# A change to a kernel

A Trainium2 kernel in Tile for eight cores. Each change is traced through the code before it is run; then its result is given, and at the end why.

## The inputs

From the reference program:

~~~python
D_MODEL = 1024
BATCH = 1
SEQ = 2048
DEPTH = 1
N_MEM = 256
HEAD_DIM = 64
SB_HEADS = 6
DSA_HEADS = 6
MEM_HEADS = 4
SB_W = SB_HEADS * HEAD_DIM
DSA_W = DSA_HEADS * HEAD_DIM
MEM_W = MEM_HEADS * HEAD_DIM
MIX_W = SB_W + DSA_W + MEM_W
KV_RANK = 128
IDX_HEADS = 8
IDX_DIM = 32
TOPK_MAX = 256
N_BUCKETS = 32
MAX_DISTANCE = 128
BLOCK_Q = 128
RMS_EPS = 1e-6
IN_SPLITS = (SB_W, SB_W, SB_W, SB_W,
             DSA_W, KV_RANK, DSA_W, IDX_HEADS * IDX_DIM, IDX_DIM, IDX_HEADS,
             MEM_W, MEM_W)
IN_COLS = sum(IN_SPLITS)
kernel_name = "hymba_sb_dsa_mem_hybrid"
_drawn_inputs = setup_float32
def setup_float32(seed: int = 0) -> dict:
    key = jax.random.key(0)
    ks = jax.random.split(key, 12)
    f32 = jnp.float32
    x = jax.random.normal(ks[0], (BATCH, SEQ, D_MODEL), f32)
    mem = jax.random.normal(ks[1], (BATCH, N_MEM, D_MODEL), f32)
    pre_norm_g = 1.0 + 0.05 * jax.random.normal(ks[2], (DEPTH, D_MODEL), f32)
    post_norm_g = 1.0 + 0.05 * jax.random.normal(ks[3], (DEPTH, D_MODEL), f32)
    w_in = jax.random.normal(ks[4], (DEPTH, D_MODEL, IN_COLS), f32) * D_MODEL ** -0.5
    w_uk = jax.random.normal(ks[5], (DEPTH, KV_RANK, DSA_HEADS, HEAD_DIM), f32) * KV_RANK ** -0.5
    w_uv = jax.random.normal(ks[6], (DEPTH, KV_RANK, DSA_HEADS, HEAD_DIM), f32) * KV_RANK ** -0.5
    kv_norm_g = 1.0 + 0.05 * jax.random.normal(ks[7], (DEPTH, KV_RANK), f32)
    w_mem_kv = jax.random.normal(ks[8], (DEPTH, D_MODEL, 2 * MEM_W), f32) * D_MODEL ** -0.5
    w_out = jax.random.normal(ks[9], (DEPTH, MIX_W, D_MODEL), f32) * MIX_W ** -0.5
    rel_bias = 0.5 * jax.random.normal(ks[10], (N_BUCKETS, DSA_HEADS), f32)
    return {"x": x, "mem": mem, "pre_norm_g": pre_norm_g, "post_norm_g": post_norm_g,
            "w_in": w_in, "w_uk": w_uk, "w_uv": w_uv, "kv_norm_g": kv_norm_g,
            "w_mem_kv": w_mem_kv, "w_out": w_out, "rel_bias": rel_bias}
def setup_float32(seed=0):
    import zlib
    import numpy as np
    out = dict(_drawn_inputs(seed))
    spreads = {}
    factors = {'kv_norm_g': 4.053}
    for name, (base, spread) in spreads.items():
        noise = np.random.default_rng([zlib.crc32(name.encode()), seed]).standard_normal(out[name].shape)
        drawn = base * np.exp(spread * noise) if base else spread * noise
        out[name] = __import__('jax').numpy.asarray(drawn.astype(out[name].dtype))
    for name, factor in factors.items():
        out[name] = (out[name] * factor).astype(out[name].dtype)
    return out
def setup_inputs():
    return {k: jnp.asarray(v).astype(jnp.bfloat16) for k, v in setup_float32(0).items()}
~~~

## The kernel

This version passes the check below. Parts that the changes do not touch are left out, as marked.

~~~python
import contextlib
import math
import numpy as np
import ml_dtypes
import concourse.bass as bass
import concourse.tile as tile
from concourse import mybir
from concourse.alu_op_type import AluOpType as A
AF = mybir.ActivationFunctionType
F32 = mybir.dt.float32
BF = mybir.dt.bfloat16
FH = mybir.dt.float16
FR = mybir.dt.float32r
PSUM = bass.MemoryType.PSUM
DRAM = bass.MemoryType.DRAM
ET = mybir.EngineType
D = 1024
S = 2048
NQ = 256
HD = 64
EPS = 1e-6
TOPK = 256
N_COARSE = 7
N_FINE = 10
C_SBQ, C_SBK, C_SBV, C_SBG = 0, 384, 768, 1152
C_DQ, C_CKV, C_DG, C_IQ, C_IK, C_IW, C_MQ, C_MG = 1536, 1920, 2048, 2432, 2688, 2720, 2728, 2984
NCOL = 3240
def input_shard_spec():
    return {"w_mem_kv": (None, None, ("core_a", "core_b", "hbm"))}
def _bucket(n):
    n = np.maximum(n, 0)
    nf = np.maximum(n, 1).astype(np.float32)
    large = 16 + (np.log(nf / np.float32(16)) / np.float32(math.log(8.0)) * np.float32(16)).astype(np.int32)
    return np.where(n < 16, n, np.minimum(large, 31))
def _consts():
    bf = ml_dtypes.bfloat16
    p = np.arange(128)
    ident = np.eye(128, dtype=np.float32)
# ... lines 39 to 65 left out
def kernel(tc, ins, outs):
# ... lines 67 to 70 left out
    carry_d = nc.inline_tensor(carry_np, "k_carry")
# ... lines 72 to 78 left out
    NT = noff[16]
    pid = nc.sync.partition_id()
    evs = [0]
    def evac(out_, in_, scale=None):
        evs[0] += 1
        if evs[0] % 2:
            if scale is None:
                return nc.vector.tensor_copy(out_, in_)
            else:
                return nc.vector.tensor_scalar(out_, in_, scale, None, A.mult)
        else:
            return nc.scalar.activation(out_, in_, AF.Copy, scale=1.0 if scale is None else scale)
    def held(on, f, *args, **kw):
        one = f(*args, **kw)
        for o in on if isinstance(on, list) else [on]:
            tc.add_manual_dep(one.ins, o.ins.name, mybir.DependencyInfo(
                mybir.DependencyClass.Sync, mybir.DependencyReason.DATA), reason="held")
        return one
    stack = contextlib.ExitStack()
    with stack:
        per = stack.enter_context(tc.tile_pool(name="per", bufs=1))
        tmp = stack.enter_context(tc.tile_pool(name="tmp", bufs=2))
        rl = stack.enter_context(tc.tile_pool(name="rl", bufs=8))
        ov = stack.enter_context(tc.tile_pool(name="ov", bufs=1))
        ps = stack.enter_context(tc.tile_pool(name="ps", bufs=1, space=PSUM))
        def bank(shape, dt, nm, b):
            return ps.tile(shape, dt, name=nm, offset=2048 * b)
        MSG = 768 + 256 + 256 + 256 + 128
        com = per.tile([128, 336], BF, name="com")
        core = per.tile([128, 1056], BF, name="core")
        Qa = per.tile([128, 6, 256], BF, name="Qa")
        msgall = per.tile([128, 8, MSG], BF, name="msgall")
        qlat = per.tile([128, 6, 256], BF, name="qlat")
        mqT = per.tile([128, 2, 256], BF, name="mqT")
        gate = per.tile([128, 8, 256], BF, name="gate")
        mix = per.tile([128, 8, 256], BF, name="mix")
        iq4 = per.tile([128, 4, 8, 16], FR, name="iq4")
        identh = per.tile([128, 128], FH, name="identh")
        Wall = per.tile([128, 16, 32], FH, name="Wall")
        Dt = per.tile([128, 6, 32], BF, name="Dt")
        ones = per.tile([128, 64], BF, name="ones")
        zer = per.tile([128, 512], BF, name="zer")
        wuv = per.tile([128, 6, 64], BF, name="wuv")
        rstd = per.tile([128, 4], F32, name="rstd")
        mhalf = per.tile([128, 1], F32, name="mhalf")
        kvg = per.tile([128, 2], F32, name="kvg")
        hl = per.tile([128, 1], F32, name="hl")
        preg = per.tile([128, 8], BF, name="preg")
        pregf = per.tile([128, 8], F32, name="pregf")
        kvgb = per.tile([128, 1], BF, name="kvgb")
        rb = per.tile([32, 6], BF, name="rb")
        rb31 = per.tile([32, 6], BF, name="rb31")
        rbd = per.tile([32, 6], BF, name="rbd")
        ss = per.tile([128, 4], F32, name="ss")
        css = per.tile([128, 2], F32, name="css")
        am = per.tile([128, 8], F32, name="am")
        ident, tri, selc = com[:, 0:128], com[:, 128:256], com[:, 256:272]
        Mq, sbm, sb01 = core[:, 0:1024], core[:, 1024:1040], core[:, 1040:1056]
        ejb = com[:, 288:336]
        o_ = [0]
        def place(nbytes):
            a = o_[0]
            o_[0] += (nbytes + 31) // 32 * 32
            return a
        O_WQ = place(32768)
        O_WK = place(14336)
        O_WI = place(4736)
        O_XKT = place(4096)
        O_XQ = place(4096)
        O_MEM = place(4096)
        O_MT = place(4096)
        O_WM = place(2048)
        O_MSG = place(3328)
        O_KT = place(1536)
        O_IK = place(1024)
        place(256)
        O_XQT = place(4096)
        O_WU = place(4096)
        O_KE = place(12288)
        O_KO = place(12288)
        O_IKA = place(8192)
        O_S = place(12288)
        O_SB = place(6144)
        O_J = place(6144)
        def ovt(shape, dt, nm, off):
            return ov.tile(shape, dt, name=nm, offset=off)
        wq = ovt([128, 8, 2048], BF, "wq", O_WQ)
        wk = ovt([128, 8, 896], BF, "wk", O_WK)
        wi_ = ovt([128, 8, 296], BF, "wi_", O_WI)
        xkT = ovt([128, 8, 256], FH, "xkT", O_XKT)
        xq = ovt([128, 2, 1024], BF, "xq", O_XQ)
        xqT = ovt([128, 8, 256], FH, "xqT", O_XQT)
        memx = ovt([128, 2, 1024], BF, "memx", O_MEM)
        mT = ovt([128, 8, 256], BF, "mT", O_MT)
        wm = ovt([128, 8, 2, 64], BF, "wm", O_WM)
        msg = ovt([128, MSG], BF, "msg", O_MSG)
        kT = ovt([128, 3, 256], BF, "kT", O_KT)
        ik = ovt([128, 256], FR, "ik", O_IK)
# ... lines 177 to 179 left out
        KE = ovt([128, 3, 2048], BF, "KE", O_KE)
        KO = ovt([128, 3, 2048], BF, "KO", O_KO)
        ikall = ovt([128, 8, 256], FR, "ikall", O_IKA)
        xk = ovt([128, 2, 1024], BF, "xk", O_S)
        jks = [ovt([128, 1024], BF, f"jk{i}", O_J + 2048 + 2048 * i) for i in range(2)]
        xns = [ovt([128, 1024], FH, f"xn{i}", O_S + 8192 + 2048 * i) for i in range(2)]
        wxk = ovt([128, 8, 128], BF, "wxk", O_S + 4096)
        wxw = ovt([128, 8, 128], BF, "wxw", O_S + 6144)
        x2 = ins["x"][0]
        wi = ins["w_in"][0].rearrange("(k p) c -> p k c", p=128)
        nc.sync.dma_start(xk[:], x2[bass.ds(pid * 256, 256), :].rearrange("(a p) d -> p a d", p=128))
        nc.sync.dma_start(com[:], com_d[:, :])
        xs = x2.rearrange("(i e) d -> i e d", e=8)
        nc.sync.dma_start(xq[:], xs[:, bass.ds(pid, 1), :].rearrange("(a p) e d -> p a (e d)", p=128))
        nc.sync.dma_start(preg[:], ins["pre_norm_g"][0].rearrange("(k p) -> p k", p=128),
                          allow_slow_non_contiguous=True)
        nc.sync.dma_start(wi_[:], wi[:, :, C_IQ:C_MQ])
        nc.sync.dma_start(KE[64:96, 0, :], carry_d[:, :])
        nc.sync.dma_start(rb[:], ins["rel_bias"][:, :])
        nc.sync.dma_start(rb31[:], ins["rel_bias"][31:32, :].partition_broadcast(32))
        oh = ovt([32, 32 * 128], BF, "oh", O_SB)
        nc.sync.dma_start(oh[:], oh_d[bass.ds(pid, 1), :, :].rearrange("a p c -> p (a c)"))
        nc.sync.dma_start(wk[:, :, 0:384], wi[:, :, C_SBK:C_SBV])
        nc.sync.dma_start(wk[:, :, 384:768], wi[:, :, C_SBV:C_SBG])
        nc.sync.dma_start(wk[:, :, 768:896], wi[:, :, C_CKV:C_DG])
        nc.sync.dma_start(memx[:], ins["mem"][0].rearrange("(a p) d -> p a d", p=128))
        nc.sync.dma_start(wm[:, :, 0, :], ins["w_mem_kv"][0].rearrange("(k p) c -> p k c", p=128))
        nc.vector.memset(mhalf[:], -0.5)
        nc.vector.memset(ones[:], 1.0)
        nc.vector.memset(zer[:], 0.0)
        nc.vector.tensor_copy(identh[:], ident)
        nc.vector.memset(Wall[:].rearrange("p g m -> p (g m)").bitcast(F32), 0.0)
        nc.vector.memset(Qa[:].rearrange("p h q -> p (h q)").bitcast(F32), 0.0)
        nc.vector.tensor_copy(hl[:], com[:, 272:273])
        nc.vector.tensor_copy(pregf[:], preg[:])
        lastn = [None, None]
        def normT(src, i0, xt):
            for a in range(2):
                jk = jks[a]
                nc.scalar.activation(jk[:], src[:, a, :], AF.Square, accum_out=ss[:, i0 + a:i0 + a + 1])
                ms = tmp.tile([128, 1], F32, tag="ms", name="ms")
                nc.vector.tensor_scalar(ms[:], ss[:, i0 + a:i0 + a + 1], 1.0 / D, EPS, A.mult, A.add)
                lastn[0] = nc.gpsimd.tensor_tensor(rstd[:, i0 + a:i0 + a + 1], ms[:], mhalf[:, 0:1], A.pow)
                xn = xns[a]
                nc.vector.tensor_scalar(xn[:], src[:, a, :], rstd[:, i0 + a:i0 + a + 1], None, A.mult)
                pt = bank([128, 8, 128], FH, "pt", 2 + a)
                for k in range(8):
                    nc.tensor.transpose(pt[:, k, :], xn[:, k * 128:(k + 1) * 128], identh[:])
                lastn[1] = nc.vector.tensor_tensor(
                    xt[:, :, a * 128:(a + 1) * 128], pt[:],
                    pregf[:].unsqueeze(2).broadcast_to([128, 8, 128]), A.mult)
        pai = [0]
        def pa(early=0):
            pai[0] += 1
            b = (pai[0] % 3, (0, 1, 4, 5, 6, 7)[pai[0] % 6])[early]
            return bank([128, 512], F32, f"pa{pai[0]}", b)
        def nb3():
            pai[0] += 1
            return pai[0] % 3
        def projT(xt, lhs, outp):
            for k in range(8):
                nc.tensor.matmul(outp, lhs(k), xt[:, k, :], start=(k == 0), stop=(k == 7))
        normT(xk, 0, xkT)
        nc.gpsimd.tensor_copy(wxk[:].rearrange("p k (c d) -> p k c d", c=4),
                              wi_[:, :, 256:288].unsqueeze(2).broadcast_to([128, 8, 4, 32]))
        pk = pa(True)
        projT(xkT, lambda k: wxk[:, k, :], pk[:, 0:256])
        e_ik = evac(ik[:], pk[:, 0:256])
        held(e_ik, nc.sync.dma_start, wq[:, :, 0:384], wi[:, :, C_SBQ:C_SBK])
        held(e_ik, nc.sync.dma_start, core[:], core_d[bass.ds(pid, 1), :, :].rearrange("a p c -> p (a c)"))
        normT(xq, 2, xqT)
        nc.gpsimd.tensor_copy(wxw[:].rearrange("p k (h q) -> p k h q", q=16),
                              wi_[:, :, 288:296].unsqueeze(3).broadcast_to([128, 8, 8, 16]))
        with tc.issue_after(lastn[0].ins):
            for T_, t, r in ((KE, 0, 96), (KE, 2, 96), (KE, 1, 64), (KO, 0, 32), (KO, 2, 32), (KO, 1, 0)):
                nc.gpsimd.memset(T_[r:r + 32, t, :].bitcast(F32), 0.0)
        with tc.issue_after(lastn[1].ins):
            for T_, t, r in ((KE, 1, 96), (KE, 2, 64), (KO, 0, 0), (KO, 1, 32), (KO, 2, 0)):
                nc.vector.tensor_copy(T_[r:r + 32, t, :], KE[64:96, 0, :])
        for i in range(2):
            pk = pa(True)
            projT(xqT, lambda k: wi_[:, k, 128 * i:128 * i + 128], pk[:, 0:256])
            pv4 = pk[:, 0:256].rearrange("p (g r q) -> p g r q", r=4, q=16)
            for hh in range(4):
                for r in range(4):
                    dst = iq4[32 * r:32 * r + 32, :, 4 * i + hh, :]
                    if i == 0:
                        nc.scalar.activation(dst, pv4[32 * hh:32 * hh + 32, :, r, :], AF.Copy)
                    else:
                        nc.vector.tensor_copy(dst, pv4[32 * hh:32 * hh + 32, :, r, :])
        nc.vector.tensor_tensor(rbd[:], rb[:], rb31[:], A.subtract)
        pk = pa(True)
        for il in range(32):
            nc.tensor.matmul(pk[:, il * 6:il * 6 + 6], oh[:, il * 128:il * 128 + 128], rbd[:], start=True, stop=True)
        nc.vector.tensor_copy(Dt[:], pk[:, 0:192].rearrange("p (i h) -> p h i", h=6))
        pk = pa(True)
        projT(xqT, lambda k: wxw[:, k, :], pk[:, 0:256])
        pkv = pk[:, 0:256].rearrange("p (b e r q) -> p b e r q", e=2, r=4, q=16)
        wv = Wall[:].rearrange("p (b e r) m -> p b e r m", e=2, r=4)
        for e in range(2):
            for b in range(2):
                nc.vector.scalar_tensor_tensor(
                    wv[:, b, e, :, 16 * e:16 * e + 16], pkv[:, b, e, :, :], 1.0 / 16.0,
                    selc.unsqueeze(1).broadcast_to([128, 4, 16]), A.mult, A.mult)
        for t in range(3):
            pk = pa(True)
            projT(xkT, lambda k: wk[:, k, 128 * t:128 * t + 128], pk[:, 0:256])
            e_kt = evac(kT[:, t, :], pk[:, 0:256])
        held(e_kt, nc.sync.dma_start, wq[:, :, 768:1152], wi[:, :, C_DQ:C_CKV])
        held(e_kt, nc.sync.dma_start, wuk[:], ins["w_uk"][0].rearrange("r h d -> r (h d)"))
        held(e_kt, nc.sync.dma_start, wuvr[:], ins["w_uv"][0].rearrange("r h d -> r (h d)"))
        held(e_kt, nc.sync.dma_start, kvgb[:], ins["kv_norm_g"][0].rearrange("(p o) -> p o", o=1),
                          allow_slow_non_contiguous=True)
        held(e_kt, nc.sync.dma_start, wq[:, :, 1536:2048], wi[:, :, C_MQ:NCOL])
        held(e_kt, nc.sync.dma_start, wq[:, :, 384:768], wi[:, :, C_SBG:C_DQ])
        held(e_kt, nc.sync.dma_start, wq[:, :, 1152:1536], wi[:, :, C_DG:C_IQ])
        with tc.collective(replica_groups=groups,
                           shared_outs=[ikall[:], KE[0:64, :, :], KO[64:128, :, :], msgall[:]], sems=4) as cc:
            s0, s1, s2, s3 = cc.sems
            n0 = cc.remote_dma_broadcast_einops(ikall[:], ik[:], remote_sem=s0, repeat="R p k -> S p R k")
            n1 = cc.remote_dma_broadcast_einops(KE[0:64, :, :], kT[0:64, :, :], remote_sem=s1,
                                                repeat="R p h k -> S p h (R k)")
            n2 = cc.remote_dma_broadcast_einops(KO[64:128, :, :], kT[64:128, :, :], remote_sem=s2,
                                                repeat="R p h k -> S p h (R k)")
            cc.wait_inc(s0, n0, acquire=[ikall[:]])
            cc.wait_inc(s1, n1, acquire=[KE[0:64, :, :]])
            cc.wait_inc(s2, n2, acquire=[KO[64:128, :, :]])
            s_t = [ovt([128, 1024], F32, "s0", O_S), ovt([128, 2048], F32, "s1", O_S + 4096)]
            sb_t = [ovt([128, 1024], BF, "sb0", O_SB), ovt([128, 2048], BF, "sb1", O_SB + 2048)]
            pdi = [0]
            def scores(qt, kc, ci):
                sps = bank([128, 512], F32, f"sps{ci}", 3)
                full = 128 * (8 * qt + 1) >= 512 * (kc + 1)
                if not full:
                    nc.tensor.matmul(sps[:], zer[:, 0:128], zer[:, 0:512], start=True, stop=False,
                                     skip_group_check=True)
                for gb in range(2):
                    rts = []
                    for r in range(4):
                        g = qt * 8 + gb * 4 + r
                        lim = min(512, 128 * (g + 1) - 512 * kc)
                        if lim <= 0:
                            continue
                        pdi[0] += 1
                        pd = bank([128, 512], F32, f"pd{pdi[0]}", 4 + pdi[0] % 4)
                        rhs = ikall[32 * r:32 * r + 32, 2 * kc:2 * kc + 2, :].rearrange("p a k -> p (a k)")
                        nc.tensor.matmul(pd[:, 0:lim], iq4[32 * r:32 * r + 32, g // 4, :, :].rearrange("p h q -> p (h q)"),
                                         rhs[:, 0:lim], start=True, stop=True, tile_position=(32 * r, 0))
                        rt = rl.tile([128, 512], FH, tag="rt", name="rt")
                        if pdi[0] % 5 in (0, 2):
                            ev = nc.vector.tensor_scalar(rt[:, 0:lim], pd[:, 0:lim], 0.0, None, A.max)
                        else:
                            ev = nc.scalar.activation(rt[:, 0:lim], pd[:, 0:lim], AF.Relu)
                        rts.append((g, r, lim, rt, ev))
                    for g, r, lim, rt, ev in rts:
                        held([x[4] for x in rts], nc.tensor.matmul, sps[32 * r:32 * r + 32, 0:lim], Wall[:, g, :], rt[:, 0:lim],
                                         start=(full and gb == 0), stop=False, skip_group_check=True,
                                         tile_position=(0, 32 * r))
                nc.vector.tensor_reduce(am[:, ci:ci + 1], sps[:], mybir.AxisListType.X, A.max,
                                        apply_absolute_value=True)
                dst = s_t[qt][:, kc * 512:kc * 512 + 512]
                kk = kc - 2 * qt
                if kk >= 0:
                    nc.vector.tensor_tensor(dst, sps[:], Mq[:, kk * 512:kk * 512 + 512], A.add)
                else:
                    nc.scalar.activation(dst, sps[:], AF.Copy)
                nc.scalar.activation(sb_t[qt][:, kc * 512:kc * 512 + 512], dst, AF.Copy)
            for ci, (qt, kc) in enumerate(((0, 0), (0, 1), (1, 0), (1, 1), (1, 2), (1, 3))):
                scores(qt, kc, ci)
            mV = msg[:, 0:768].rearrange("p (a c) -> p a c", a=2)
            mC = msg[:, 768:1024].rearrange("p (a c) -> p a c", a=2)
            mCT = msg[:, 1024:1280]
            mMT = msg[:, 1280:1536]
            for a in range(2):
                pk = pa()
                for k in range(8):
                    nc.tensor.matmul(pk[:], xkT[:, k, a * 128:(a + 1) * 128], wk[:, k, 384:896],
                                     start=(k == 0), stop=(k == 7))
                evac(mV[:, a, :], pk[:, 0:384])
                jk = jks[a]
                nc.scalar.activation(jk[:, 0:128], pk[:, 384:512], AF.Square, accum_out=css[:, a:a + 1])
                ms = tmp.tile([128, 1], F32, tag="ms", name="ms")
                nc.vector.tensor_scalar(ms[:], css[:, a:a + 1], 1.0 / 128, EPS, A.mult, A.add)
                rs = tmp.tile([128, 1], F32, tag="rs", name="rs")
                nc.gpsimd.tensor_tensor(rs[:], ms[:], mhalf[:, 0:1], A.pow)
                nc.vector.tensor_scalar(mC[:, a, :], pk[:, 384:512], rs[:], None, A.mult)
            pt = bank([128, 8, 128], BF, "ptc", nb3())
            for a in range(2):
                nc.tensor.transpose(pt[:, a, :], mC[:, a, :], ident)
            nc.vector.tensor_copy(mCT, pt[:, 0:2, :].rearrange("p a c -> p (a c)"))
            for t in range(3):
                pk = pa()
                projT(xqT, lambda k: wq[:, k, 128 * t:128 * t + 128], pk[:, 0:256])
                nc.vector.tensor_scalar(Qa[0:64, 2 * t, :], pk[0:64, 0:256], 0.125, None, A.mult)
                nc.scalar.activation(Qa[64:128, 2 * t + 1, :], pk[64:128, 0:256], AF.Copy, scale=0.125)
            for a in range(2):
                pt = bank([128, 8, 128], BF, f"ptm{a}", nb3())
                for k in range(8):
                    nc.tensor.transpose(pt[:, k, :], memx[:, a, k * 128:(k + 1) * 128], ident)
                nc.scalar.activation(mT[:, :, a * 128:(a + 1) * 128], pt[:], AF.Copy)
            nc.gpsimd.tensor_copy(wm[:, :, 1, :], wm[:, :, 0, :])
            pk = pa()
            projT(mT, lambda k: wm[:, k, :, :].rearrange("p a c -> p (a c)"), pk[:, 0:256])
            evac(mMT, pk[:, 0:256])
            pk = pa()
            for a in range(2):
                for k in range(8):
                    nc.tensor.matmul(pk[:, a * 64:a * 64 + 64], mT[:, k, a * 128:(a + 1) * 128], wm[:, k, 0, :],
                                     start=(k == 0), stop=(k == 7))
            e_msg = evac(msg[:, 1536:1664], pk[:, 0:128])
            n3 = cc.remote_dma_broadcast_einops(msgall[:], msg[:], remote_sem=s3, repeat="R p k -> S p R k")
            cc.wait_inc(s3, n3, acquire=[msgall[:]])
        def KQ(h):
            return (KE if h % 2 == 0 else KO), h // 2, 64 * (h % 2)
        def Vk(j, c0, c1):
            return msgall[:, j // 2, (j % 2) * 384 + c0:(j % 2) * 384 + c1]
        SP = ovt([128, 6, NT], BF, "SP", O_WK)
        last_sp = []
        for j in range(16):
            n, o = nn[j], noff[j]
            for t in range(3):
                u = 3 * j + t
                pz = bank([128, 2, 256], F32, f"pza{u}", 4 + u % 4)
                for e in range(2):
                    h = 2 * t + e
                    K, tt, r = KQ(h)
                    nc.tensor.matmul(pz[:, e, 0:n], K[:, tt, j * 128:(j + 1) * 128], Qa[:, h, 16 * j:256],
                                     start=(e == 0), stop=(e == 1), skip_group_check=True)
                last_sp.append(nc.scalar.activation(SP[:, 2 * t:2 * t + 2, o:o + n], pz[:, :, 0:n], AF.Softplus))
            nc.gpsimd.tensor_tensor(SP[:, :, o:o + 16], SP[:, :, o:o + 16],
                                    sb01.unsqueeze(1).broadcast_to([128, 6, 16]), A.mult)
        tc_after = contextlib.ExitStack()
        for one in last_sp[-4:]:
            tc_after.enter_context(tc.issue_after(one.ins))
        nc.vector.tensor_copy(kvg[:, 0:1], kvgb[:])
        nc.vector.tensor_scalar(kvg[:, 1:2], kvg[:, 0:1], 0.125, None, A.mult)
        nc.vector.tensor_scalar(wuv[:].rearrange("p h d -> p (h d)"), wuvr[:], kvg[:, 0:1], None, A.mult)
        pt = bank([128, 8, 128], BF, "ptu", nb3())
        for t in range(3):
            nc.tensor.transpose(pt[:, t, :], wuk[:, t * 128:(t + 1) * 128], ident)
        nc.vector.tensor_copy(wukT[:], pt[:, 0:3, :])
        for t in range(3):
            pk = pa()
            projT(xqT, lambda k: wq[:, k, 768 + 128 * t:768 + 128 * t + 128], pk[:, 0:256])
            dq = tmp.tile([128, 256], BF, tag="dq", name="dq")
            evac(dq[:], pk[:, 0:256])
            for e in range(2):
                pq = pa()
                nc.tensor.matmul(pq[:, 0:256], wukT[64 * e:64 * e + 64, t, :], dq[64 * e:64 * e + 64, :],
                                 start=True, stop=True)
                nc.vector.tensor_scalar(qlat[:, 2 * t + e, :], pq[:, 0:256], kvg[:, 1:2], None, A.mult)
        for t in range(2):
            pk = pa()
            projT(xqT, lambda k: wq[:, k, 1536 + 128 * t:1536 + 128 * t + 128], pk[:, 0:256])
            evac(mqT[:, t, :], pk[:, 0:256], scale=0.125)
        with tc_after:
            pc = bank([128, 2, 256], F32, "pc", 3)
            pos = {0: (2, 0), 2: (3, 0), 1: (0, 0), 3: (1, 0), 4: (2, 1), 5: (0, 1)}
            started = set()
            for j in range(16):
                n, o = nn[j], noff[j]
                for h in range(6):
                    c, s = pos[h]
                    held(last_sp[-4:], nc.tensor.matmul, pc[32 * c:32 * c + 32, s, 16 * j:256],
                         ejb[:, 16 - j:48 - j], SP[:, h, o:o + n],
                         start=(c not in started), stop=False, skip_group_check=True,
                         tile_position=(0, 32 * c))
                    started.add(c)
            ths = []
            for s in range(2):
                th = tmp.tile([128, 256], BF, tag="th", name="th")
                for r0, r1 in ((0, 128),) if s == 0 else ((0, 32), (64, 96)):
                    nc.scalar.activation(th[r0:r1, :], pc[r0:r1, s, :], AF.Copy, scale=hl[r0:r1, :])
                ths.append(th)
            for h in range(6):
                c, s = pos[h]
                sl = slice(32 * c, 32 * c + 32)
                nc.vector.tensor_tensor(Qa[sl, h, :], pc[sl, s, :], ths[s][sl, :], A.subtract)
            sm = per.tile([128, 64], F32, name="sm")
            sc = iter(range(64))
            def col():
                i = next(sc)
                return sm[:, i:i + 1]
            L = [1024, 2048]
            junk = [ovt([128, 1024], BF, "junk0", O_J), ovt([128, 2048], BF, "junk1", O_J + 2048)]
            sh_t = [ovt([128, 1024], FH, "sh0", O_SB), ovt([128, 2048], FH, "sh1", O_SB + 2048)]
            W, mid, cnt, stp, hw, rhw, nb, midf = [[col() for _ in range(2)] for _ in range(8)]
            for q in range(2):
                a0, a1 = (0, 2) if q == 0 else (2, 6)
                nc.vector.tensor_reduce(W[q], am[:, a0:a1], mybir.AxisListType.X, A.max)
                nc.vector.tensor_scalar(W[q], W[q], 1.0001, 1e-20, A.mult, A.add)
                nc.vector.memset(mid[q], 0.0)
                nc.vector.memset(midf[q], 1.02)
            def step(q, src, m, width, last):
                nc.vector.tensor_scalar(junk[q][:], src, m, 0.0, A.is_ge, A.add, accum_out=cnt[q])
                nc.vector.tensor_scalar(stp[q], cnt[q], float(TOPK), 1.0 if last else 0.5, A.is_ge, A.subtract)
                nc.vector.scalar_tensor_tensor(m, stp[q], width, m, A.mult, A.add)
            wid = per.tile([128, 2, N_COARSE], F32, name="wid")
            for q in range(2):
                for i in range(N_COARSE):
                    nc.vector.tensor_scalar(wid[:, q, i:i + 1], W[q], 0.5 ** i, None, A.mult)
                nc.vector.tensor_scalar(hw[q], W[q], 0.5 ** N_COARSE + 0.5 ** 8.9, None, A.mult)
                nc.vector.reciprocal(rhw[q], hw[q])
            for it in range(N_COARSE):
                for q in range(2):
                    step(q, sb_t[q][:], mid[q], wid[:, q, it:it + 1], False)
            for q in range(2):
                nc.vector.scalar_tensor_tensor(nb[q], mid[q], -1.0, rhw[q], A.mult, A.mult)
                nc.vector.tensor_scalar(nb[q], nb[q], 1.0, None, A.add)
                nc.scalar.activation(sh_t[q][:], s_t[q][:], AF.Relu, scale=rhw[q], bias=nb[q])
            for it in range(N_FINE):
                for q in range(2):
                    step(q, sh_t[q][:], midf[q], 0.5 ** it, it == N_FINE - 1)
            for t in (6, 7, 0, 1, 2, 3, 4, 5):
                c0 = 384 + 128 * t if t < 3 else (1152 + 128 * (t - 3) if t < 6 else 1792 + 128 * (t - 6))
                pk = pa()
                projT(xqT, lambda k: wq[:, k, c0:c0 + 128], pk[:, 0:256])
                tg = tmp.tile([128, 256], F32, tag="tg", name="tg")
                nc.scalar.activation(tg[:], pk[:, 0:256], AF.Tanh, scale=0.5)
                nc.vector.scalar_tensor_tensor(gate[:, t, :], tg[:], 1.0, pk[:, 0:256], A.add, A.mult)
            pm_ = ovt([128, 2, 4, 256], BF, "pm_", O_IKA)
            for m in range(2):
                pl = bank([128, 4, 256], F32, "plm", 0)
                for h in range(4):
                    r = 64 * (h % 2)
                    nc.tensor.matmul(pl[:, 2 * (h % 2) + h // 2, :],
                                     msgall[r:r + 64, h, 1280 + m * 128:1280 + m * 128 + 128],
                                     mqT[r:r + 64, h // 2, :], start=True, stop=True, skip_group_check=True)
                nc.scalar.activation(pm_[:, m, :, :], pl[:], AF.Exp)
            po2 = bank([128, 2, 256], F32, "po2", 2)
            ls2 = bank([128, 2, 256], F32, "ls2", 3)
            sto = set()
            for m in range(2):
                for h in range(4):
                    e = h % 2
                    vv = msgall[:, 4 + h, 1536 + m * 64:1536 + m * 64 + 64]
                    nc.tensor.matmul(po2[64 * e:64 * e + 64, h // 2, :], vv, pm_[:, m, 2 * (h % 2) + h // 2, :],
                                     start=(e not in sto), stop=False, skip_group_check=True)
                    nc.tensor.matmul(ls2[64 * e:64 * e + 64, h // 2, :], ones[:], pm_[:, m, 2 * (h % 2) + h // 2, :],
# ... lines 519 to 553 left out
            PP = ovt([128, 6, NT], BF, "PP", O_WQ)
# ... lines 555 to 587 left out
            for q in range(2):
# ... lines 589 to 633 left out
                s1 = tmp.tile([128, 1], F32, tag="ms", name="s1")
                nc.scalar.activation(jk[:], py[:], AF.Square, accum_out=s1[:])
                s1b = tmp.tile([128, 1], F32, tag="s1b", name="s1b")
                nc.vector.tensor_scalar(s1b[:], s1[:], 1.0 / D, EPS, A.mult, A.add)
                s2 = tmp.tile([128, 1], F32, tag="rs", name="s2")
# ... lines 639 to 650 left out
~~~

## The check

Each version is built for the chip and then run in the instruction-level simulator with its race detector on. The run must end, and the outputs must be finite and agree with the reference within bounds. A version can fail by a data race, a semaphore race, a deadlock, NaN or inf, wrong values, a read of memory that it has not written, or a refusal by the build. The simulator fills memory that was never written with NaN and refuses most reads of bytes that still belong to an earlier tile. Tile gives a tile its slot at its first write; tiles of one tag take their slots in the order in which the code first writes them, while other ready work may be reordered; a deadlock over slots is found when the kernel is built.

## Change 1, to the kernel above

~~~diff
--- before.py
+++ after.py
@@ -231,11 +231,11 @@
         pai = [0]
         def pa(early=0):
             pai[0] += 1
-            b = (pai[0] % 3, (0, 1, 4, 5, 6, 7)[pai[0] % 6])[early]
+            b = (pai[0] % 2, (0, 1, 4, 5, 6, 7)[pai[0] % 6])[early]
             return bank([128, 512], F32, f"pa{pai[0]}", b)
         def nb3():
             pai[0] += 1
-            return pai[0] % 3
+            return pai[0] % 2
         def projT(xt, lhs, outp):
             for k in range(8):
                 nc.tensor.matmul(outp, lhs(k), xt[:, k, :], start=(k == 0), stop=(k == 7))
@@ -253,9 +253,6 @@
         with tc.issue_after(lastn[0].ins):
             for T_, t, r in ((KE, 0, 96), (KE, 2, 96), (KE, 1, 64), (KO, 0, 32), (KO, 2, 32), (KO, 1, 0)):
                 nc.gpsimd.memset(T_[r:r + 32, t, :].bitcast(F32), 0.0)
-        with tc.issue_after(lastn[1].ins):
-            for T_, t, r in ((KE, 1, 96), (KE, 2, 64), (KO, 0, 0), (KO, 1, 32), (KO, 2, 0)):
-                nc.vector.tensor_copy(T_[r:r + 32, t, :], KE[64:96, 0, :])
         for i in range(2):
             pk = pa(True)
             projT(xqT, lambda k: wi_[:, k, 128 * i:128 * i + 128], pk[:, 0:256])
@@ -293,6 +290,8 @@
         held(e_kt, nc.sync.dma_start, wq[:, :, 1536:2048], wi[:, :, C_MQ:NCOL])
         held(e_kt, nc.sync.dma_start, wq[:, :, 384:768], wi[:, :, C_SBG:C_DQ])
         held(e_kt, nc.sync.dma_start, wq[:, :, 1152:1536], wi[:, :, C_DG:C_IQ])
+        for T_, t, r in ((KE, 1, 96), (KE, 2, 64), (KO, 0, 0), (KO, 1, 32), (KO, 2, 0)):
+            held(e_kt, nc.sync.dma_start, T_[r:r + 32, t, :], carry_d[:, :])
         with tc.collective(replica_groups=groups,
                            shared_outs=[ikall[:], KE[0:64, :, :], KO[64:128, :, :], msgall[:]], sems=4) as cc:
             s0, s1, s2, s3 = cc.sems
@@ -306,35 +305,108 @@
             cc.wait_inc(s2, n2, acquire=[KO[64:128, :, :]])
             s_t = [ovt([128, 1024], F32, "s0", O_S), ovt([128, 2048], F32, "s1", O_S + 4096)]
             sb_t = [ovt([128, 1024], BF, "sb0", O_SB), ovt([128, 2048], BF, "sb1", O_SB + 2048)]
+            def pin(one):
+                return tc.keep_in_program_order(one)
+            mV = msg[:, 0:768].rearrange("p (a c) -> p a c", a=2)
+            mC = msg[:, 768:1024].rearrange("p (a c) -> p a c", a=2)
+            mCT = msg[:, 1024:1280]
+            mMT = msg[:, 1280:1536]
+            vpk = {}
+            def f_v(a, half):
+                if half == 0:
+                    vpk[a] = pa()
+                pk = vpk[a]
+                for k in range(4 * half, 4 * half + 4):
+                    pin(nc.tensor.matmul(pk[:], xkT[:, k, a * 128:(a + 1) * 128], wk[:, k, 384:896],
+                                         start=(k == 0), stop=(k == 7)))
+                if half == 0:
+                    return
+                jk = jks[a]
+                nc.scalar.activation(jk[:, 0:128], pk[:, 384:512], AF.Square, accum_out=css[:, a:a + 1])
+                nc.scalar.activation(mV[:, a, :], pk[:, 0:384], AF.Copy)
+                ms = tmp.tile([128, 1], F32, tag="ms", name="ms")
+                nc.vector.tensor_scalar(ms[:], css[:, a:a + 1], 1.0 / 128, EPS, A.mult, A.add)
+                rs = tmp.tile([128, 1], F32, tag="rs", name="rs")
+                nc.gpsimd.tensor_tensor(rs[:], ms[:], mhalf[:, 0:1], A.pow)
+                nc.vector.tensor_scalar(mC[:, a, :], pk[:, 384:512], rs[:], None, A.mult)
+            def f_sbq(t):
+                pk = pa()
+                for k in range(8):
+                    pin(nc.tensor.matmul(pk[:, 0:256], wq[:, k, 128 * t:128 * t + 128], xqT[:, k, :],
+                                         start=(k == 0), stop=(k == 7)))
+                nc.vector.tensor_scalar(Qa[0:64, 2 * t, :], pk[0:64, 0:256], 0.125, None, A.mult)
+                nc.scalar.activation(Qa[64:128, 2 * t + 1, :], pk[64:128, 0:256], AF.Copy, scale=0.125)
+            def f_mt(a):
+                pt = bank([128, 8, 128], BF, f"ptm{a}", nb3())
+                for k in range(8):
+                    pin(nc.tensor.transpose(pt[:, k, :], memx[:, a, k * 128:(k + 1) * 128], ident))
+                nc.scalar.activation(mT[:, :, a * 128:(a + 1) * 128], pt[:], AF.Copy)
+            def f_ct():
+                pt = bank([128, 8, 128], BF, "ptc", nb3())
+                for a in range(2):
+                    pin(nc.tensor.transpose(pt[:, a, :], mC[:, a, :], ident))
+                nc.vector.tensor_copy(mCT, pt[:, 0:2, :].rearrange("p a c -> p (a c)"))
+            def f_mk():
+                pk = pa()
+                for k in range(8):
+                    pin(nc.tensor.matmul(pk[:, 0:256], wm[:, k, :, :].rearrange("p a c -> p (a c)"), mT[:, k, :],
+                                         start=(k == 0), stop=(k == 7)))
+                evac(mMT, pk[:, 0:256])
+            def f_mn():
+                pk = pa()
+                for a in range(2):
+                    for k in range(8):
+                        pin(nc.tensor.matmul(pk[:, a * 64:a * 64 + 64], mT[:, k, a * 128:(a + 1) * 128],
+                                             wm[:, k, 0, :], start=(k == 0), stop=(k == 7)))
+                evac(msg[:, 1536:1664], pk[:, 0:128])
+            fillers = [lambda: f_v(0, 0), lambda: f_v(0, 1), lambda: f_v(1, 0), lambda: f_v(1, 1),
+                       lambda: f_mt(0), lambda: f_mt(1), lambda: f_sbq(0), lambda: f_sbq(1), lambda: f_sbq(2),
+                       f_ct, f_mk, f_mn]
             pdi = [0]
-            def scores(qt, kc, ci):
-                sps = bank([128, 512], F32, f"sps{ci}", 3)
-                full = 128 * (8 * qt + 1) >= 512 * (kc + 1)
-                if not full:
-                    nc.tensor.matmul(sps[:], zer[:, 0:128], zer[:, 0:512], start=True, stop=False,
-                                     skip_group_check=True)
+            batches = []
+            for ci, (qt, kc) in enumerate(((0, 0), (0, 1), (1, 0), (1, 1), (1, 2), (1, 3))):
                 for gb in range(2):
-                    rts = []
+                    gs = []
                     for r in range(4):
                         g = qt * 8 + gb * 4 + r
                         lim = min(512, 128 * (g + 1) - 512 * kc)
-                        if lim <= 0:
-                            continue
-                        pdi[0] += 1
-                        pd = bank([128, 512], F32, f"pd{pdi[0]}", 4 + pdi[0] % 4)
-                        rhs = ikall[32 * r:32 * r + 32, 2 * kc:2 * kc + 2, :].rearrange("p a k -> p (a k)")
-                        nc.tensor.matmul(pd[:, 0:lim], iq4[32 * r:32 * r + 32, g // 4, :, :].rearrange("p h q -> p (h q)"),
-                                         rhs[:, 0:lim], start=True, stop=True, tile_position=(32 * r, 0))
-                        rt = rl.tile([128, 512], FH, tag="rt", name="rt")
-                        if pdi[0] % 5 in (0, 2):
-                            ev = nc.vector.tensor_scalar(rt[:, 0:lim], pd[:, 0:lim], 0.0, None, A.max)
-                        else:
-                            ev = nc.scalar.activation(rt[:, 0:lim], pd[:, 0:lim], AF.Relu)
-                        rts.append((g, r, lim, rt, ev))
-                    for g, r, lim, rt, ev in rts:
-                        held([x[4] for x in rts], nc.tensor.matmul, sps[32 * r:32 * r + 32, 0:lim], Wall[:, g, :], rt[:, 0:lim],
+                        if lim > 0:
+                            gs.append((g, r, lim))
+                    if gs:
+                        batches.append((ci, qt, kc, gb, gs))
+            def dots(b):
+                ci, qt, kc, gb, gs = b
+                rts = []
+                for g, r, lim in gs:
+                    pdi[0] += 1
+                    pd = bank([128, 512], F32, f"pd{pdi[0]}", 4 + pdi[0] % 4)
+                    rhs = ikall[32 * r:32 * r + 32, 2 * kc:2 * kc + 2, :].rearrange("p a k -> p (a k)")
+                    pin(nc.tensor.matmul(
+                        pd[:, 0:lim], iq4[32 * r:32 * r + 32, g // 4, :, :].rearrange("p h q -> p (h q)"),
+                        rhs[:, 0:lim], start=True, stop=True, tile_position=(32 * r, 0)))
+                    rt = rl.tile([128, 512], FH, tag="rt", name="rt")
+                    if pdi[0] % 5 in (0, 2):
+                        nc.vector.tensor_scalar(rt[:, 0:lim], pd[:, 0:lim], 0.0, None, A.max)
+                    else:
+                        nc.scalar.activation(rt[:, 0:lim], pd[:, 0:lim], AF.Relu)
+                    rts.append((g, r, lim, rt))
+                return rts
+            cur = {}
+            def heads(b, rts, end):
+                ci, qt, kc, gb, gs = b
+                full = 128 * (8 * qt + 1) >= 512 * (kc + 1)
+                if ci not in cur:
+                    cur[ci] = bank([128, 512], F32, f"sps{ci}", 2 + ci % 2)
+                    if not full:
+                        pin(nc.tensor.matmul(cur[ci][:], zer[:, 0:128], zer[:, 0:512], start=True, stop=False,
+                                             skip_group_check=True))
+                sps = cur[ci]
+                for g, r, lim, rt in rts:
+                    pin(nc.tensor.matmul(sps[32 * r:32 * r + 32, 0:lim], Wall[:, g, :], rt[:, 0:lim],
                                          start=(full and gb == 0), stop=False, skip_group_check=True,
-                                         tile_position=(0, 32 * r))
+                                         tile_position=(0, 32 * r)))
+                if not end:
+                    return
                 nc.vector.tensor_reduce(am[:, ci:ci + 1], sps[:], mybir.AxisListType.X, A.max,
                                         apply_absolute_value=True)
                 dst = s_t[qt][:, kc * 512:kc * 512 + 512]
@@ -343,50 +415,22 @@
                     nc.vector.tensor_tensor(dst, sps[:], Mq[:, kk * 512:kk * 512 + 512], A.add)
                 else:
                     nc.scalar.activation(dst, sps[:], AF.Copy)
-                nc.scalar.activation(sb_t[qt][:, kc * 512:kc * 512 + 512], dst, AF.Copy)
-            for ci, (qt, kc) in enumerate(((0, 0), (0, 1), (1, 0), (1, 1), (1, 2), (1, 3))):
-                scores(qt, kc, ci)
-            mV = msg[:, 0:768].rearrange("p (a c) -> p a c", a=2)
-            mC = msg[:, 768:1024].rearrange("p (a c) -> p a c", a=2)
-            mCT = msg[:, 1024:1280]
-            mMT = msg[:, 1280:1536]
-            for a in range(2):
-                pk = pa()
-                for k in range(8):
-                    nc.tensor.matmul(pk[:], xkT[:, k, a * 128:(a + 1) * 128], wk[:, k, 384:896],
-                                     start=(k == 0), stop=(k == 7))
-                evac(mV[:, a, :], pk[:, 0:384])
-                jk = jks[a]
-                nc.scalar.activation(jk[:, 0:128], pk[:, 384:512], AF.Square, accum_out=css[:, a:a + 1])
-                ms = tmp.tile([128, 1], F32, tag="ms", name="ms")
-                nc.vector.tensor_scalar(ms[:], css[:, a:a + 1], 1.0 / 128, EPS, A.mult, A.add)
-                rs = tmp.tile([128, 1], F32, tag="rs", name="rs")
-                nc.gpsimd.tensor_tensor(rs[:], ms[:], mhalf[:, 0:1], A.pow)
-                nc.vector.tensor_scalar(mC[:, a, :], pk[:, 384:512], rs[:], None, A.mult)
-            pt = bank([128, 8, 128], BF, "ptc", nb3())
-            for a in range(2):
-                nc.tensor.transpose(pt[:, a, :], mC[:, a, :], ident)
-            nc.vector.tensor_copy(mCT, pt[:, 0:2, :].rearrange("p a c -> p (a c)"))
-            for t in range(3):
-                pk = pa()
-                projT(xqT, lambda k: wq[:, k, 128 * t:128 * t + 128], pk[:, 0:256])
-                nc.vector.tensor_scalar(Qa[0:64, 2 * t, :], pk[0:64, 0:256], 0.125, None, A.mult)
-                nc.scalar.activation(Qa[64:128, 2 * t + 1, :], pk[64:128, 0:256], AF.Copy, scale=0.125)
-            for a in range(2):
-                pt = bank([128, 8, 128], BF, f"ptm{a}", nb3())
-                for k in range(8):
-                    nc.tensor.transpose(pt[:, k, :], memx[:, a, k * 128:(k + 1) * 128], ident)
-                nc.scalar.activation(mT[:, :, a * 128:(a + 1) * 128], pt[:], AF.Copy)
-            nc.gpsimd.tensor_copy(wm[:, :, 1, :], wm[:, :, 0, :])
-            pk = pa()
-            projT(mT, lambda k: wm[:, k, :, :].rearrange("p a c -> p (a c)"), pk[:, 0:256])
-            evac(mMT, pk[:, 0:256])
-            pk = pa()
-            for a in range(2):
-                for k in range(8):
-                    nc.tensor.matmul(pk[:, a * 64:a * 64 + 64], mT[:, k, a * 128:(a + 1) * 128], wm[:, k, 0, :],
-                                     start=(k == 0), stop=(k == 7))
-            e_msg = evac(msg[:, 1536:1664], pk[:, 0:128])
+                dsb = sb_t[qt][:, kc * 512:kc * 512 + 512]
+                if ci < 4:
+                    nc.gpsimd.tensor_copy(dsb, dst)
+                else:
+                    nc.scalar.activation(dsb, dst, AF.Copy)
+            prev = None
+            for bi, b in enumerate(batches):
+                rts = dots(b)
+                if prev is not None:
+                    heads(prev[0], prev[1], prev[0][0] != b[0])
+                prev = (b, rts)
+                if fillers:
+                    fillers.pop(0)()
+            heads(prev[0], prev[1], True)
+            for f in fillers:
+                f()
             n3 = cc.remote_dma_broadcast_einops(msgall[:], msg[:], remote_sem=s3, repeat="R p k -> S p R k")
             cc.wait_inc(s3, n3, acquire=[msgall[:]])
         def KQ(h):
~~~

### Trace

1. The hunks, in order.
 - `pa`/`nb3`: late PSUM banks go from `% 3` to `% 2`, so banks 0 and 1; bank 2 is freed.
 - Five `nc.vector.tensor_copy(T_[r:r + 32, t, :], KE[64:96, 0, :])` under `issue_after(lastn[1].ins)` go away.
 - Five DMAs from `carry_d` to the same slices appear, each `held` on `e_kt`.
 - The score code is split into `batches`, `dots` (banks 4 to 7, tag `rt`) and `heads` (`sps` banks 2 and 3); the `held` on the evacuations goes, and `pin` is added on TensorE work.
 - The message work becomes twelve `fillers`: `f_v`, `f_mt`, `f_sbq`, `f_ct`, `f_mk`, `f_mn`.
 - The last hunk removes the straight-line forms and moves four of the six casts to `sb_t` to GpSimd.

2. Banks 0 and 1: can one late bank be asked for while its old tile is still needed? `f_v(0, 0)` takes a bank and `f_v(0, 1)` finishes it; between them only `dots` and `heads` run, which use banks 4 to 7 and 2 to 3, and no `pa()` call intervenes. After that each filler evacuates its own bank. In the later `dq` loop, `pk` takes one bank, the first `pq` the other, and the second `pq` returns to the bank of `pk`; `pk` is already read by `evac(dq[:], pk[:, 0:256])`, on which the first `pq` depends. `plm` at bank 0 has 4 x 256 x 4 = 4096 bytes, banks 0 and 1, and follows the gate evacuations. No cycle arises.

3. Carry rows: does anything read the five slices before they are written? The old source was `KE[64:96, 0, :]`, itself loaded from `carry_d[:, :]`, so the bytes and the shape [32, 2048] agree. The destinations are (KE,1,96), (KE,2,64), (KO,0,0), (KO,1,32), (KO,2,0). The memsets cover (KE,0,96), (KE,2,96), (KE,1,64), (KO,0,32), (KO,2,32), (KO,1,0). With the first carry load, all three `t` of rows 64 to 127 of KE and rows 0 to 63 of KO are covered once. The shared outputs in KE and KO are `KE[0:64]` and `KO[64:128]`, disjoint in partitions. The first reader is the `pza` matmul, a tile read that gets its wait. The removed `issue_after` ordered only the removed copies.

4. Batches by hand. ci=0 (0,0): gb 0 gives lim 128, 256, 384, 512; gb 1 gives 512 four times. ci=1 (0,1): gb 0 has lim at most 512 - 512 = 0 and is dropped; gb 1 gives 128 to 512. ci=2 and ci=3: two batches each at 512. ci=4 (1,2): g=8 gives 1152 - 1024 = 128, and so on; two batches. ci=5 (1,3): gb 0 is dropped. The total is 2+1+2+2+2+1 = 10, each of four groups, 40 dots as in the old code.

5. `rt` slots: eight exist. Trip 0 fills four, trip 1 fills four, then `heads` of batch 0 reads its four. Trip 2 needs four more, and those readers stand earlier in program order. The last trip is the same, and `heads(prev[0], prev[1], True)` drains the tail. Does the pinned TensorE order wait on something behind it? Trip 3's dots need pd banks, whose readers write trip 2's `rt`; those need only slots read in trip 1. This closes without a cycle.

6. `sps`: `cur[ci]` is created at the first `heads` of ci, bank `2 + ci % 2`. ci=2 reuses bank 2 after ci=0 ended, since `prev[0][0] != b[0]` is true at the change of ci. `full` holds for ci=2 (1152 >= 512) and ci=3 (1152 >= 1024); there gb=0 has `start` on all four quadrants with lim 512. For the others the zero matmul over 128 partitions starts the bank. By the Trainium skill's PSUM page a `first_mm` clears the bank on the quadrants written; the four starts use different quadrants, so none clears another's sums.

7. The removed `held` over all four evacuations: is a data edge lost? Each head matmul reads its own `rt`, and that read carries the edge to its evacuation. The dots of a batch use row tile r, with pd banks cycling in fours; every batch has four groups, so a bank always gets the same row tile and never two different ones at once.

8. New GpSimd cast: `nc.gpsimd.tensor_copy(dsb, dst)` reads `s_t` F32 and writes `sb_t` BF, both SBUF, no PSUM operand. It is legal for that engine.

9. `f_v`: the square is read from PSUM by ScalarE with `accum_out=css[:, a:a + 1]`, then `mV` by ScalarE, then `mC` by VectorE, all on one pk bank; cross-engine bank order is added by the tracking. `f_ct` is filler index 9, after both `f_v` pairs, so `mC` is written. `f_sbq` reads `wq[:, k, 0:384]`, loaded under `held(e_ik, ...)`.

10. `f_mk` reads `wm[:, k, :, :].rearrange("p a c -> p (a c)")`, 128 columns made of a=0 and a=1. Who writes each? a=0 comes from `nc.sync.dma_start(wm[:, :, 0, :], ...)`. For a=1 the old code had `nc.gpsimd.tensor_copy(wm[:, :, 1, :], wm[:, :, 0, :])`, just before the `mMT` projection. That line is among the removed ones of the last hunk.

11. Is it added elsewhere? The added lines name `wm` only in `f_mk` and `f_mn`, both as matmul operands. The printed setup writes only `wm[:, :, 0, :]`. Lines 177 to 179 lie among the tile definitions, ahead of every DMA, so a copy of half 1 from the loaded half has no place there; lines 39 to 78 precede the tile itself. Lines 519 onward come after `f_mk`.

12. Could an older tile's bytes supply the values? `wm` is at `O_WM`, 8 x 2 x 64 x 2 = 2048 bytes, placed after `O_MT` and before `O_MSG`; the printed overlays at that time sit at `O_S`, `O_SB`, `O_J`. Half of those bytes per k (columns 64 to 127) have no writer. The stationary operand of every `f_mk` matmul has 64 unwritten columns on all 128 partitions.

13. Consequence: output partitions 64 to 127 of `pk` come from those columns, go to `mMT`, are broadcast in `msg`, and feed `plm` for odd heads (`r = 64`). The load of unwritten SBUF comes before any NaN can appear in a result.

14. Weighing. Bank rotation, `rt` slots, carry DMAs and the pinned order all close. The lost writer of `wm[:, :, 1, :]` is certain on every schedule and is met at the first `f_mk` matmul. NaN in the outputs would be its later sign. Semantics of `tc.keep_in_program_order` rest on the builder, and no printed line gives it a failure. The forecast is a read of never-written memory.

Verdict before the run: it reads memory that it has not written, or goes out of bounds (chance of passing: 2 in 100).

### Result

The version read memory that it had not written, or went out of bounds.

~~~text
concourse.bass_interp.WorkerFailure: Worker process crashed during simulation: 2 (exit code 1), 6 (exit code 1), 8 (exit code 1)
Worker 2 raised RuntimeError: Attempt to read data for sbuf tensor wm_147 (id: 42) accessed memory that's partially uninitialized
(The other workers' errors are in this exception's `raised`, and on stderr.)
~~~

## Trying a fix

Steps 10 to 12 found it: wm_147 is `wm`, whose half 1 lost its only printed writer, and workers 2, 6 and 8 crashed. A repair can fill `wm[:, :, 1, :]` before the projection; the start of `f_mk`, its only printed reader, restores the old position.

~~~diff
--- before.py
+++ after.py
@@ -348,4 +348,5 @@
                 nc.vector.tensor_copy(mCT, pt[:, 0:2, :].rearrange("p a c -> p (a c)"))
             def f_mk():
+                nc.gpsimd.tensor_copy(wm[:, :, 1, :], wm[:, :, 0, :])
                 pk = pa()
                 for k in range(8):
~~~

The copy writes columns 64 to 127 of every k from the loaded half, and the `f_mk` matmuls wait for it as a tile dependency. It needs no new bytes or slot. It stands after the four GpSimd casts, none of which needs `f_mk`, so no cycle arises. What remains is a second fault hidden by the early crash: the unheld head matmuls, the pinned order, or a left-out use of `e_msg`. None of these shows in the printed lines. Chance of passing: 88 in 100.

The patched version passed the check.

The pass confirms that the lost copy was the fault and that no second one lay behind it for the check; the patched version was not run on a chip. A left-out use of `e_msg` was no longer open when the patch was tried: the failing version had been built and had reached the simulator, and a use of a name that is not defined would have stopped it before that. The patch cures the fault. It gives up no part of the change, though the copy now stands between the batch loop and its reader and could stand before the loop, since it needs only the load of `wm`. No hunk was tested alone.

## Why change 1 failed

The rule that a read of unwritten bytes fails comes from the check. Before the change the GpSimd copy stood directly before the `mMT` projection, so the read came after it in program order and Tile made it wait.

A chip would be harmed too: the matmul would take whatever bytes lie in the second half, and by the code its output partitions 64 to 127 go to `mMT`, are broadcast, and are used by the heads with `r = 64`. Not run.

The trace in hindsight. The forecast was right, and by the real cause. Steps 10 and 11 decided it. Recounted, step 12's 8 x 2 x 64 x 2 = 2048 bytes and its 64 unwritten columns per `k` hold, as do step 4's 2+1+2+2+2+1 = 10 batches and 40 dots. One clause is loose: step 2 says that after the first pair each filler evacuates its own bank, but `f_v(1, 0)` leaves its bank to `f_v(1, 1)`; no `pa()` call comes between them, so the closure stands. Step 11 set aside lines 177 to 179 and the other omitted lines by their place, an inference that the message bears out: no left-out line fills the second half before the read. The failing run reached the simulator, so the build found no deadlock over slots, as steps 2 and 5 held. That stop did not test what runs after the first `f_mk` matmul; the pass of the patched version supports the data order on banks and `rt` slots and the carry rows in the simulator.

To carry over. When straight-line code is recut into functions, list each removed statement, above all a small copy standing between two blocks, and find its new place or another writer for every byte that the moved reads cover.
